# A change to a kernel

A Trainium2 kernel in raw Bass. Each change is traced through the code before it is run; then its result is given, and at the end why.

## The inputs

From the reference program:

~~~python
D_MODEL = 1024
BATCH = 1
SEQ = 128
DEPTH = 2
DEC_BATCH = 1
DEC_SEQ = 512
PAST_LEN = 128
GRID_W = 64
N_EVEN = (DEPTH + 1) // 2
N_ODD = DEPTH // 2
NORM_EPS = 1e-6
GDN_HEADS = 4
GDN_DK = 128
GDN_DV = 128
GDN_CONV_W = 5
GDN_CHUNK = 64
HY_CH = 512
HY_ORDER = 2
HY_CONV_W = 3
HY_EMB = 33
HY_BANDS = (HY_EMB - 1) // 2
HY_FILTER_HIDDEN = 64
HY_DECAY_TARGET = 1e-2
HY_SHORT_DECAY_PCT = 0.3
HY_LONG_DECAY_PCT = 1.5
GQA_HEADS = 4
GQA_KV_HEADS = 2
GQA_HEAD_DIM = 128
MLA_HEADS = 4
MLA_Q_RANK = 256
MLA_KV_RANK = 128
MLA_NOPE_DIM = 128
MLA_ROPE_DIM = 64
MLA_V_DIM = 128
ROPE_THETA = 10000.0
Q_BLOCK = 128
GDN_QK_W = GDN_HEADS * GDN_DK
GDN_W = GDN_HEADS * GDN_DV
EVEN_SPLITS = (GDN_QK_W, GDN_QK_W, GDN_W, 2 * GDN_HEADS, 2 * GDN_HEADS, GDN_W, HY_CH, HY_CH, HY_CH, HY_CH)
EVEN_IN = sum(EVEN_SPLITS)
EVEN_MIX = GDN_W + HY_CH
GQA_W = GQA_HEADS * GQA_HEAD_DIM
GQA_KV_W = GQA_KV_HEADS * GQA_HEAD_DIM
MLA_W = MLA_HEADS * MLA_V_DIM
ODD_IN = sum(ODD_SPLITS)
~~~

The reference program's inputs, by name, type and shape:

~~~text
x_prompt: float32 [1, 128, 1024]
x_sample: float32 [1, 512, 1024]
state_gdn_fwd: float32 [1, 1, 4, 128, 128]
state_gdn_bwd: float32 [1, 1, 4, 128, 128]
cache_gqa_k: float32 [1, 1, 128, 2, 128]
cache_gqa_v: float32 [1, 1, 128, 2, 128]
cache_mla_ckv: float32 [1, 1, 128, 128]
cache_mla_kpe: float32 [1, 1, 128, 64]
c: float32 [1, 1024]
c_ctx: float32 [1024]
mod_w: float32 [2, 1024, 3072]
mod_b: float32 [2, 3072]
pre_norm_g: float32 [2, 1024]
post_norm_g: float32 [2, 1024]
even_in_w: float32 [1, 1024, 4112]
gdn_conv_w: float32 [1, 5, 1536]
gdn_a_log: float32 [1, 2, 4]
gdn_dt_bias: float32 [1, 2, 4]
gdn_norm_g: float32 [1, 128]
hyena_conv_w: float32 [1, 3, 1536]
hyena_conv_b: float32 [1, 1536]
hyena_ffn_w1: float32 [1, 33, 64]
hyena_ffn_b1: float32 [1, 64]
hyena_ffn_w2: float32 [1, 64, 64]
hyena_ffn_b2: float32 [1, 64]
hyena_ffn_w3: float32 [1, 64, 2048]
hyena_sin_freq: float32 [1, 2, 64]
hyena_bias: float32 [1, 2, 512]
even_out_w: float32 [1, 1024, 1024]
odd_in_w: float32 [1, 1024, 2496]
gqa_q_norm_g: float32 [1, 128]
gqa_k_norm_g: float32 [1, 128]
mla_q_norm_g: float32 [1, 256]
mla_q_up: float32 [1, 256, 768]
mla_kv_norm_g: float32 [1, 128]
mla_kv_up: float32 [1, 128, 1024]
odd_out_w: float32 [1, 1024, 1024]
~~~

## The kernel

This version passes the check below. Parts that the changes do not touch are left out, as marked.

~~~python
import math
from contextlib import ExitStack
import numpy as np
import concourse.bass as bass
from concourse import mybir
F32 = mybir.dt.float32
I32 = mybir.dt.int32
ALU = mybir.AluOpType
ACT = mybir.ActivationFunctionType
AXX = mybir.AxisListType.X
P = 128
D = 1024
KD = D // P
LS, LP = 512, 128
NT = (LS + LP) // P
TS = LS // P
TP = TS
TOK = LS + LP
H = 4
CH = 512
EPS = 1e-6
BANKS = 8
Q0, K0, V0, AB0, ZG0, HV0, HX10, HX20, HG0 = 0, 512, 1024, 1536, 1552, 2064, 2576, 3088, 3600
GQ0, GK0, GG0, MQ0, MG0 = 0, 512, 1024, 1536, 1984
RQ, RKV, ROPE = 256, 128, 64
WC = 256
WSLOTS = 3
ZPAD = TOK + 8
CMW = TOK + 4
CMP = LS + 4
BASE = 16
LEVELS = [16, 32, 64]
GROUPS = [[0, 1], [2, 3, 4]]
CHAINS = [2 * len(g) for g in GROUPS]
EARLY = [(0, j) for j in range(8)]
LATE = [(1, j) for j in range(8)] + [(0, j) for j in range(8, 12)]
LAST = [(1, j) for j in range(8, 12)]
def row(which):
    return ("row%d.%d" % which, 1)
def col(which):
    return ("col%d.%d" % which, 1)
def with_two(name, n):
    return [(name, 3), row(LATE[n]), col(LATE[n]), row(LATE[n + 1]), col(LATE[n + 1])]
SPEC_PAIRS = [("spec%d" % n, 2) for n in range(12)]
FILLS = [("film", 2), ("vectors", 2), ("film2", 2), ("filt0", 2 * NT), row((0, 0)), ("filt1", 2 * NT),
         col((0, 0)), row((0, 1)), row((0, 2))] \
    + SPEC_PAIRS[0:2] + [col((0, 1)), col((0, 2)), row((0, 3))] + SPEC_PAIRS[2:4] + [col((0, 3)), row((0, 4))] \
    + SPEC_PAIRS[4:6] + [col((0, 4)), row((0, 5))] + SPEC_PAIRS[6:8] + [col((0, 5)), row((0, 6))] \
    + SPEC_PAIRS[8:10] + [col((0, 6)), row((0, 7))] + SPEC_PAIRS[10:12] + [col((0, 7))] \
    + [("hT0", 2 * NT)] + with_two("hv0", 0) + with_two("hv1", 2) + with_two("hx10", 4) + [("tr_hv", NT)] \
    + with_two("hx11", 6) + with_two("hx20", 8) \
    + [("tr_hx", NT), ("fft0", 10), ("hx21", 3), ("hg0", 3), ("fft0_back", 5), ("ab", 1), ("fft1", 10), ("hg1", 3),
       ("in_q0", 3), ("fft1_back", 5)] + with_two("in_q1", 10) + [
         ("in_k0", 3), ("cumsum", 1), ("tr_q", NT), ("in_k1", 3), ("in_v0", 3), ("tr_k", NT),
         ("sums01", 4), ("in_v1", 3), ("back", 2 * NT), ("keys01", 4), ("sums23", 4), ("in_z1", 3), ("sums4", 2),
         ("tr_v", NT),
         ("inv0", CHAINS[0]), ("inv0_0", 3 * CHAINS[0]), ("keys2", 2), ("inv0_1", 3 * CHAINS[0]), ("keys3", 2),
         ("inv0_2", 3 * CHAINS[0]), ("keys4", 2), ("in_z0", 3),
         ("inv1", CHAINS[1]), ("inv1_0", 3 * CHAINS[1]), ("inv1_1", 3 * CHAINS[1]), ("inv1_2", 3 * CHAINS[1]),
         ("scan", 10 * NT),
         ("gate0", 4), ("tr_o", NT), ("out0", 4 * NT),
         row(LAST[0]), row(LAST[1]), ("hT1.0", 2), row(LAST[2]), ("hT1.1", 2), row(LAST[3]), ("hT1.2", 6),
         col(LAST[0]), col(LAST[1]), col(LAST[2]), col(LAST[3]), ("in_tm", 6 * NT), ("in_g", 12), ("tr_att", 3 * NT + 1),
         ("q_nope", 5), ("q_pe", NT), ("k_nope", 6), ("v_up", NT + 1), ("tr_qpe", NT),
         ("att", 8 * 11 + 2 * 3 + 4), ("out1", 4 * NT)]
UNITS = [("sample", 0), ("sample", 1), ("sample", 2), ("sample", 3), ("prompt", 0),
         ("sample", 4), ("sample", 5), ("sample", 6), ("sample", 7), ("prompt", 4)]
def fill_starts(fills):
    start, at = {}, 0
    for name, n in fills:
        start[name] = at
        at += n
    return start
GATE_UNITS = (4, 6)
def unit_fills(at):
    table = [None] * len(UNITS)
    order = [("s", 0), ("s", 1)]
    for u in range(len(UNITS)):
        order += [("t", u)] + ([("s", u + 2)] if u + 2 < len(UNITS) else []) + [("p", u)]
    for kind, u in order:
        n = {"s": 5, "t": 5, "p": 1}[kind] if UNITS[u][0] == "sample" else 1
        table[u] = dict(table[u] or {}, **{kind: at})
        at += n
        if kind == "p" and u in GATE_UNITS:
            table[u]["g"] = at
            at += 2
    return table
def inverse_fills(start):
    sums = {0: start["sums01"], 1: start["sums01"] + 2, 2: start["sums23"], 3: start["sums23"] + 2,
            4: start["sums4"]}
    keys = {0: start["keys01"], 1: start["keys01"] + 2, 2: start["keys2"], 3: start["keys3"], 4: start["keys4"]}
    groups = []
    for n, tiles in enumerate(GROUPS):
        groups.append({"tiles": tiles, "chains": [(t, d) for t in tiles for d in range(2)], "T1": start[f"inv{n}"],
                       "levels": [start[f"inv{n}_{l}"] for l in range(len(LEVELS))]})
    return groups, sums, keys
SCAN = [TP, 0, 1, 2, 3]
NORM_ORDER = [TP, 1, 2, 0, 3]
def constants():
    f32 = np.float32
    out = {}
    out["k_ident"] = np.eye(P, dtype=f32)
    e, c = np.arange(P)[:, None], np.arange(P)[None, :]
    out["k_masks"] = np.concatenate([e <= c, e < c, e >= c, e > c], axis=1).astype(f32)
    lvl = [(e // BASE == c // BASE).astype(f32), (e % BASE == c[:, 0:BASE]).astype(f32),
           (e // BASE % 2 == 0).astype(f32), (e // BASE % 2 == 1).astype(f32), np.zeros((P, 14), f32)]
    for d in range(2):
        for b in LEVELS:
            cols = np.arange(P).reshape(-1, 2, b)[:, d, :].reshape(1, -1)
            rows = np.arange(P)[:, None]
            lvl.append(((rows // (2 * b) == cols // (2 * b)) & ((rows // b) % 2 == 1 - d)).astype(f32))
    out["k_levels"] = np.concatenate(lvl, axis=1)
    n = LS
# ... lines 114 to 144 left out
    for width in (128, ROPE):
        r = width // 2
        half = r // 2
        inv = (10000.0 ** (-np.arange(half, dtype=f32) * 2.0 / r)).astype(f32)
        cs, sn = [], []
        for where in (pos // 64, pos % 64):
            a = (where.astype(f32)[:, None] * inv[None, :]).astype(f32)
            cs += [np.cos(a), np.cos(a)]
            sn += [-np.sin(a), np.sin(a)]
# ... lines 154 to 156 left out
def program(nc, a, out, consts):
    start = fill_starts(FILLS)
    ctx = ExitStack()
    with ctx:
        def sb(name, shape, dt=F32):
            return ctx.enter_context(nc.sbuf_tensor(name, shape, dt))
        def sem(name):
            return ctx.enter_context(nc.semaphore(name))
        ps = ctx.enter_context(nc.psum_tensor("ps", [P, BANKS, 512], F32))
        ctx.enter_context(nc.allow_non_contiguous_dma("small parameter vectors"))
        hT = sb("hT", [P, KD, TOK])
# ... lines 168 to 193 left out
        def view(at, *shape):
            n = int(np.prod(shape))
            v = phase[:, at:at + n]
            if len(shape) == 1:
                return v
            names = "abcd"[:len(shape)]
            return v.rearrange(f"p ({' '.join(names)}) -> p {' '.join(names)}",
                               **{k: s for k, s in zip(names, shape)})
# ... lines 202 to 227 left out
        YP = xreg[:, 0:NT * 512].rearrange("p (t n) -> p t n", t=NT)
        YQ = xreg[:, NT * 512:2 * NT * 512].rearrange("p (t n) -> p t n", t=NT)
# ... lines 230 to 232 left out
        Uinv = view(12800, 2 * NT, 512)
        intraT = view(17920, 2 * NT, 512)
        o_acc = view(23040, NT, 512)
        levels = view(25616, 160 + 2 * 64 * len(LEVELS))
# ... lines 237 to 243 left out
        def two(ap):
            return ap.rearrange("p (d n) -> p d n", d=2)
        Tinv = [two(view(n, 1024)) for n in (0, 1024)] + [two(hflat[:, n:n + 1024]) for n in (0, 1024, 2048)]
        Xl = [two(mflat[:, n:n + 512]) for n in (0, 512)] + [two(hflat[:, n:n + 512]) for n in (3072, 3584, 4096)]
        wall = wring[:, :, :, :].rearrange("p s k c -> p (s k c)")
        LT = [two(wall[:, n:n + 1024]) for n in (0, 1024, 2048, 3072)] + [two(xs[:, 4128:5152])]
        TH = [H * len(g) for g in GROUPS]
# ... lines 251 to 256 left out
        def spread(n, e):
            v = xs[:, 2048 + 192 * e:2240 + 192 * e] if e < 10 else view(27408 + 192 * (e - 10), 192)
            return v[:, 0:BASE * TH[n]].rearrange("p (h c) -> p h c", h=TH[n])
        gm0 = [two(xs[:, n:n + 1024]) for n in (2048, 3072)]
        rr, vn, S, Sp = dec[0], dec[1], gm0[0], gm0[1]
# ... lines 262 to 276 left out
        probT = [view(7936, NT, 512), view(10496, NT, 512)]
        GE, BE, CS, EG, NEG, TOT, KDF, GL, T0, T1, T3 = range(11)
        bank_full = [sem(f"bank_full{b}") for b in range(BANKS)]
        bank_free = [sem(f"bank_free{b}") for b in range(BANKS)]
# ... lines 281 to 319 left out
        Ysum_ready = sem("Ysum_ready")
        YQ_ready = sem("YQ_ready")
        hy_done = sem("hy_done")
        g_chain = sem("g_chain")
        g_act = sem("g_act")
        g_ready = sem("g_ready")
        o_zero = sem("o_zero")
        scal_ready = sem("scal_ready")
        sq2_ready = sem("sq2_ready")
        ss_ready = sem("ss_ready")
        rinv_ready = sem("rinv_ready")
        normed = sem("normed")
        expd = sem("expd")
        masked = sem("masked")
        U1_ready = sem("U1_ready")
        kd_ready = sem("kd_ready")
        S_ready = sem("S_ready")
        osq_ready = sem("osq_ready")
        oss_ready = sem("oss_ready")
        orstd_ready = sem("orstd_ready")
        on_ready = sem("on_ready")
        diag_ready = sem("diag_ready")
        ysq_ready = sem("ysq_ready")
        yrstd_ready = sem("yrstd_ready")
        x_ready = sem("x_ready")
        z_ready = sem("z_ready")
        osum_ready = sem("osum_ready")
        oinv_ready = sem("oinv_ready")
        onorm_ready = sem("onorm_ready")
        qpe_ready = sem("qpe_ready")
        cache_out = sem("cache_out")
# ... lines 351 to 360 left out
        turned_f = [start["hT0"] + n for n in range(2 * NT)], \
            [start["hT1.%d" % min(n // 2, 2)] + (n % 2 if n < 4 else n - 4) for n in range(2 * NT)]
        inv_groups, sum_f, key_f = inverse_fills(start)
        units = unit_fills(start["att"])
        last_tr = [g["levels"][-1] + 3 * len(g["chains"]) - 1 for g in inv_groups]
        def bank(f):
            return ps[:, f % BANKS, :]
        def wait_full(eng, f):
            eng.wait_ge(bank_full[f % BANKS], f // BANKS + 1)
        def wait_free(eng, f):
            if f >= BANKS:
                eng.wait_ge(bank_free[f % BANKS], f // BANKS)
        def wait_drained(eng, f):
            eng.wait_ge(bank_free[f % BANKS], f // BANKS + 1)
        def full(f):
            return bank_full[f % BANKS]
        def free(f):
            return bank_free[f % BANKS]
        def wchunk(i):
            return wring[:, slot_of[i], :, :]
        def wait_chunk(eng, i):
            eng.wait_ge(w_landed[slot_of[i]], 16 * (slot_of[:i].count(slot_of[i]) + 1))
        def toks(t):
            return slice(t * P, t * P + P)
        def cols(t):
            return slice(t * P, t * P + P) if t < TS else slice(CMP, CMP + P)
        def halves(ap, b):
            return ap.rearrange("p (h n two b) -> p h n two b", h=H, two=2, b=b)
        def chunk_list():
# ... lines 390 to 392 left out
            def modulation_chunk(which):
                return (mod[which[0]], WC * which[1], WC, row_f[which])
# ... lines 395 to 397 left out
            for n, f in enumerate(hy_rows):
                lst.append((even, columns[n], WC, f + 2))
                if n < 5:
                    lst += [late.pop(0), late.pop(0)]
            for half, f in enumerate(hy_gates):
                lst.append((even, HG0 + WC * half, WC, f + 2))
            for j, f in enumerate(qkv_f):
                lst.append((even, (Q0, K0, V0)[j // 2] + WC * (j % 2), WC, f + 2))
                if j == 1:
                    lst += late
            lst.append((even, ZG0 + WC, WC, start["in_z1"] + 2))
            lst.append((even, ZG0, WC, start["in_z0"] + 2))
            for j in range(4):
                lst.append((a["even_out_w"][0], WC * j, WC, start["out0"] + NT * j + NT - 1))
            lst += [modulation_chunk(which) for which in LAST]
            for n, c0 in enumerate((GQ0, GQ0 + WC, GK0, GK0 + WC, MQ0, MQ0 + WC)):
                lst.append((odd, c0, WC if n < 5 else RKV + ROPE, start["in_tm"] + NT * n + NT - 1))
            for j, c0 in enumerate((GG0, GG0 + WC, MG0, MG0 + WC)):
                lst.append((odd, c0, WC, start["in_g"] + 3 * j + 2))
            for j in range(4):
                lst.append((a["odd_out_w"][0], WC * j, WC, start["out1"] + NT * j + NT - 1))
            return lst
        chunks = chunk_list()
# ... lines 421 to 423 left out
        z1_at = chunk_of[start["in_z1"] + 2]
        slot_of = [i % WSLOTS for i in range(len(EARLY))]
        evens = 0
        for _, _, _, last in chunks[len(EARLY):z1_at - 4]:
# ... lines 428 to 445 left out
            def load_chunk(i):
                w, c0, n, last = chunks[i]
                if last == start["out0"] + NT - 1:
                    wait_full(sp, last_tr[-1])
                earlier = [n_ for n_ in range(i) if slot_of[n_] == slot_of[i]]
                if earlier:
                    wait_full(sp, chunks[earlier[-1]][3])
                sp.dma_start(wchunk(i)[:, :, 0:n], w[:, c0:c0 + n].rearrange("(k p) n -> p k n", p=P))\
                  .then_inc(w_landed[slot_of[i]], 16)
# ... lines 455 to 476 left out
        def _(pool):
            steps = [0]
            def chained(ins):
                steps[0] += 1
                ins.then_inc(pool_step, 1)
                pool.wait_ge(pool_step, steps[0])
# ... lines 483 to 508 left out
            def inverse_roots(dst, src, n, ready):
                chained(nc.gpsimd.tensor_scalar(src, src, 1.0 / n, EPS, ALU.mult, ALU.add))
                nc.gpsimd.tensor_tensor(dst, src, eps[:, 2:3].broadcast_to([P, src.shape[1]]), ALU.pow)\
                    .then_inc(ready, 1)
# ... lines 513 to 522 left out
            pool.wait_ge(hy_done, 5)
            pool.dma_start(levels, consts["k_levels"]).then_inc(gdn_in, 16)
            for n, src in enumerate((q_tm, k_tm)):
                for t in range(NT):
# ... lines 527 to 543 left out
            pool.wait_ge(g_act, 2)
            pool.wait_ge(U1_ready, 2 * NT)
            def root_heads(n):
                pool.wait_ge(oss_ready, n + 1)
                st = slice(4 * NORM_ORDER[n], 4 * NORM_ORDER[n] + 4)
                inverse_roots(stat[:, 1, st], stat[:, 0, st], P, orstd_ready)
# ... lines 550 to 621 left out
        def _(act):
            steps = [0]
            def chained(ins):
                steps[0] += 1
                ins.then_inc(act_step, 1)
                act.wait_ge(act_step, steps[0])
            def square_x(layer, t):
                if layer == 0:
                    act.wait_ge(x_in, 32)
                else:
                    act.wait_ge(x_ready, t + 1)
                if t >= 1 or layer == 1:
                    act.wait_ge(sq_ready, NT * layer + t)
                nc.scalar.activation(sqs_l[layer], x[:, t, :], ACT.Square, accum_out=stat[:, 0, t:t + 1])\
                    .then_inc(sq_ready, 1)
# ... lines 637 to 646 left out
            def take_sine(layer):
                act.wait_ge(arg_ready, layer + 1)
                nc.scalar.activation(h2, h2, ACT.Sin).then_inc(sin_ready, 1)
            def take_modulation_rows(which):
                for group in (EARLY, LATE):
                    if which in group[2:]:
                        wait_full(act, col_f[group[group.index(which) - 2]])
                f = row_f[which]
                wait_full(act, f)
                nc.scalar.activation(rows_at[which], bank(f)[:, 0:WC], ACT.Copy).then_inc(free(f), 1)
# ... lines 657 to 669 left out
            def take_even(f, dst):
                wait_full(act, f)
                nc.scalar.activation(dst, bank(f), ACT.Copy).then_inc(free(f), 1)
            def scale_x(t):
                act.wait_ge(rstd_ready, t + 1)
                nc.scalar.activation(x[:, t, :], x[:, t, :], ACT.Copy, scale=stat[:, 1, t:t + 1])\
                    .then_inc(xn_ready, 1)
            act.wait_ge(taps_ready, 4)
            for o in range(2):
# ... lines 679 to 713 left out
                else:
                    scale_x(4)
            def modulate_x(layer, tiles):
                for t in tiles:
                    f = turned_f[layer][2 * t]
                    wait_full(act, f)
                    if t == 0:
                        act.wait_ge(acol_ready, layer + 1)
                    for k in range(4):
                        c = 0 if t < TS else 1
                        ins = nc.scalar.activation(hT[:, k, toks(t)], bank(f)[:, k * P:k * P + P],
                                                   ACT.Identity, bias=modc_l[layer][:, k, c:c + 1],
                                                   scale=acol_l[layer][:, k, c:c + 1])
                    ins.then_inc(free(f), 1)
            modulate_x(0, range(NT))
            def take_gates(f, m0):
                for m in range(2):
                    wait_full(act, f + m)
                    nc.scalar.activation(mix[:, m0 + m, 0:LS], bank(f + m), ACT.Silu).then_inc(free(f + m), 1)
                wait_full(act, f + 2)
                nc.scalar.activation(mix[:, m0:m0 + 2, LS:TOK],
                                     bank(f + 2)[:, 0:2 * P].rearrange("p (m n) -> p m n", m=2), ACT.Silu)\
                    .then_inc(free(f + 2), 1)
# ... lines 737 to 752 left out
            def take_turned(f0, dst):
                for t in range(NT):
                    wait_full(act, f0 + t)
                    nc.scalar.activation(dst[:, t, :], bank(f0 + t), ACT.Copy).then_inc(free(f0 + t), 1)
# ... lines 757 to 769 left out
            act.wait_ge(ab_in, 48)
            chained(nc.scalar.activation(gsm[:, T1, :, :], gsm[:, T1, :, :], ACT.Exp))
            nc.scalar.activation(gsm[:, T1, :, :], gsm[:, T1, :, :], ACT.Ln, bias=1.0)
            nc.scalar.activation(alog, alog, ACT.Exp)
            nc.scalar.activation(gsm[:, BE, :, :], ab[:, :, 8:16], ACT.Exp, scale=-1.0).then_inc(g_act, 1)
            def silu_rows(dst, n):
                for m in range(4):
                    act.wait_ge(conv_ready, n + m + 1)
                    nc.scalar.activation(dst[:, m, :], dst[:, m, :], ACT.Silu).then_inc(cm_ready, 1)
# ... lines 779 to 811 left out
            take_rows(qkv_f[5], 11)
            for t in range(NT):
                for n, dst in enumerate((qT, kT)):
                    f = start["back"] + 2 * t + n
                    wait_full(act, f)
                    nc.scalar.activation(dst[:, :, toks(t)], bank(f).rearrange("p (h c) -> p h c", h=H), ACT.Copy)\
                        .then_inc(free(f), 1)
            for t in (2, 3):
                take_decays(t)
            silu_rows(v_cm, 20)
            take_gates(start["in_z1"], 2)
            take_decays(4)
            take_turned(start["tr_v"], v_tm)
            for n, g in enumerate(inv_groups):
                chains, nch = g["chains"], len(g["chains"])
                for m, (t, d) in enumerate(chains):
                    f = g["T1"] + m
                    wait_full(act, f)
                    nc.scalar.activation(Tinv[t][:, d, :], bank(f), ACT.Copy).then_inc(free(f), 1)
                for l in range(len(LEVELS)):
                    for m, (t, d) in enumerate(chains):
                        f = g["levels"][l] + 2 * nch + m
                        wait_full(act, f)
                        nc.scalar.activation(Uinv[:, 2 * t + d, :], bank(f), ACT.Copy).then_inc(free(f), 1)
                if n == 0:
                    take_gates(start["in_z0"], 0)
            wait_drained(act, last_tr[-1])
            for d, nm in enumerate(("state_gdn_fwd", "state_gdn_bwd")):
                act.dma_start(S[:, d, :].rearrange("p (h v) -> p h v", h=H),
                              a[nm][0, 0].rearrange("h k v -> k h v")).then_inc(state_in, 16)
            def square_heads(n):
                t = NORM_ORDER[n]
                step = {TP: 0, 1: 3, 2: 3, 0: 4, 3: 4}[t]
                wait_drained(act, start["scan"] + 10 * step + 9)
                if n >= 2:
                    act.wait_ge(oss_ready, n - 1)
                nc.scalar.activation(pflat[:, (n % 2) * 512:(n % 2) * 512 + 512], o_acc[:, t, :], ACT.Square)\
                    .then_inc(osq_ready, 1)
            for n in range(NT):
                square_heads(n)
            def take_gate_rows(f0, n, layer):
                for i in range(n, n + 2):
                    f = f0 + i - n
                    wait_full(act, f)
                    nc.scalar.activation(gb_l[layer][:, i // 2, (i % 2) * 512:(i % 2) * 512 + 512], bank(f), ACT.Copy)\
                        .then_inc(free(f), 1)
# ... lines 858 to 980 left out
            def take_probT(u):
                kind, h = UNITS[u]
                for k in range(5 if kind == "sample" else 1):
                    f = units[u]["t"] + k
                    wait_full(act, f)
                    nc.scalar.activation(probT[u % 2][:, k, :], bank(f), ACT.Copy).then_inc(free(f), 1)
# ... lines 987 to 996 left out
        def _(pe):
            def mm(o, l, r, first=True, last=True):
                return nc.tensor.matmul(o, l, r, start=first, stop=last)
            idn = ident[:, :]
            def keep_busy(f, n):
                wait_free(pe, f)
                for _ in range(n):
                    mm(bank(f), idn, masks[:, :])
            def spread_gates(f0, ns, diag, ready):
                pe.wait_ge(diag_ready, ready)
                for i, n in enumerate(ns):
                    f = f0 + i
                    wait_free(pe, f)
                    for k in range(4):
                        ins = mm(bank(f)[:, k * P:k * P + P], ones, diag[:, 4 * (n % (diag.shape[1] // 4)) + k, :])
                    ins.then_inc(full(f), 1)
            def gather_modulation(which):
                f = row_f[which]
                wait_free(pe, f)
                pe.wait_ge(scond_ready, 2)
                i = chunk_of[f]
                wait_chunk(pe, i)
                for k in range(KD):
                    q = 32 * (k % 4)
                    ins = nc.tensor.matmul(bank(f)[q:q + 32, 0:WC], scond[:, k, :], wchunk(i)[:, k, :],
                                           start=k < 4, stop=k >= 4, tile_position=(0, q))
                ins.then_inc(full(f), 1)
            def turn_modulation(which):
                f = col_f[which]
                wait_free(pe, f)
                wait_drained(pe, row_f[which])
                for m in range(2):
                    ins = nc.tensor.transpose(bank(f)[:, m * P:m * P + P], rows_at[which][:, m * P:m * P + P], idn)
                ins.then_inc(full(f), 1)
# ... lines 1031 to 1106 left out
            def project_cm(f, pair=()):
# ... lines 1108 to 1110 left out
                for m in range(2):
# ... lines 1112 to 1117 left out
                    if m == 0 and pair:
                        gather_modulation(pair[0])
                        waiting.append(pair[0])
                wait_free(pe, f + 2)
                for m in range(2):
# ... lines 1123 to 1126 left out
                if pair:
                    gather_modulation(pair[1])
                    waiting.append(pair[1])
            def turn4(f, src):
                wait_free(pe, f)
                for h in range(H):
                    ins = nc.tensor.transpose(bank(f)[:, h * P:h * P + P], src(h), idn)
                ins.then_inc(full(f), 1)
# ... lines 1135 to 1137 left out
            def parity_cols(t):
                at = 2 * P * (t % 2) + t // 2
                return slice(at, at + 2 * P - 1, 2) if t < TS else cols(t)
            def turn_hyena(n):
                pe.wait_ge(conv_ready, 4 * n + 4)
                for t in range(NT):
                    turn4(tr_hy[n] + t, lambda m: cm[:, n, m, parity_cols(t)])
# ... lines 1145 to 1151 left out
            for o in range(2):
# ... lines 1153 to 1178 left out
                Y = [[YP[:, 0, :], YP[:, 1, :], Ydiff[:, 2, :], Ydiff[:, 3, :]],
# ... lines 1180 to 1216 left out
            def project_qkv(j):
                project_cm(qkv_f[j], LATE[10:12] if j == 1 else ())
            def sum_decays(t):
                for d in range(2):
                    f = sum_f[t] + d
                    wait_free(pe, f)
                    for h in range(H):
                        ins = mm(bank(f)[:, h * P:h * P + P],
                                 gsm[:, GE, t, 4 * d + h:4 * d + h + 1].broadcast_to([P, P]),
                                 masks[:, 2 * d * P:2 * d * P + P])
                    ins.then_inc(full(f), 1)
            def key_products(t):
                for m, other in enumerate((kT, qT)):
                    f = key_f[t] + m
                    wait_free(pe, f)
                    for h in range(H):
                        ins = mm(bank(f)[:, h * P:h * P + P], kT[:, h, toks(t)], other[:, h, toks(t)])
                    ins.then_inc(full(f), 1)
            def turn_cm(f0, src, ready):
                pe.wait_ge(cm_ready, ready)
                for t in range(NT):
                    turn4(f0 + t, lambda m: src[:, m, cols(t)])
            project_qkv(1)
            project_qkv(2)
# ... lines 1241 to 1251 left out
            turn_cm(start["tr_k"], cm[:, 1, :, :], 8)
            keep_busy(sum_f[0], 5)
            sum_decays(0)
            sum_decays(1)
            project_qkv(5)
            keep_busy(start["back"], 4)
            for t in range(NT):
                for n, src in enumerate((q_tm, k_tm)):
                    pe.wait_ge(normed, 2 * t + n + 1)
                    turn4(start["back"] + 2 * t + n, lambda h: src[:, t, h * P:h * P + P])
            for t in (0, 1):
                wait_drained(pe, start["back"] + 2 * t + 1)
                key_products(t)
            sum_decays(2)
            sum_decays(3)
            project_cm(start["in_z1"])
            sum_decays(4)
            keep_busy(start["tr_v"], 2)
            turn_cm(start["tr_v"], v_cm, 12)
            wait_drained(pe, start["back"] + 2 * NT - 1)
            for g in inv_groups:
                chains, nch = g["chains"], len(g["chains"])
                keep_busy(g["T1"], 5 if g is inv_groups[1] else 3)
                for n, (t, d) in enumerate(chains):
                    pe.wait_ge(U1_ready, 2 * t + d + 1)
                    turn4(g["T1"] + n, lambda h: Uinv[:, 2 * t + d, h * P:h * P + P])
                for l, b in enumerate(LEVELS):
                    fl = g["levels"][l]
                    for n, (t, d) in enumerate(chains):
                        wait_drained(pe, g["T1"] + n if l == 0 else g["levels"][l - 1] + nch + n)
                        wait_free(pe, fl + n)
                        Tv = halves(Tinv[t][:, d, :], b)
                        for h in range(H):
                            ins = mm(bank(fl + n)[:, h * 64:h * 64 + 64], LT[t][:, d, h * P:h * P + P],
                                     Tv[:, h, :, d, :])
                        ins.then_inc(full(fl + n), 1)
                    for n, (t, d) in enumerate(chains):
                        if l > 0:
                            wait_drained(pe, g["levels"][l - 1] + 2 * nch + n)
                        wait_drained(pe, fl + n)
                        wait_free(pe, fl + nch + n)
                        for h in range(H):
                            ins = mm(bank(fl + nch + n)[:, h * 64:h * 64 + 64],
                                     Uinv[:, 2 * t + d, h * P:h * P + P], Xl[t][:, d, h * 64:h * 64 + 64])
                        ins.then_inc(full(fl + nch + n), 1)
                    for n, (t, d) in enumerate(chains):
                        wait_drained(pe, fl + nch + n)
                        turn4(fl + 2 * nch + n, lambda h: Tinv[t][:, d, h * P:h * P + P])
                    if g is inv_groups[0]:
                        key_products(GROUPS[1][l])
                if g is inv_groups[0]:
                    project_cm(start["in_z0"])
            wait_drained(pe, last_tr[-1])
            for i, s in enumerate(SCAN):
                fs = start["scan"] + 10 * i
                St = Sp if s == TP else S
                tt = [s, s if s == TP else TS - 1 - s]
                for d in range(2):
                    if i > 1:
                        wait_drained(pe, fs - 4 + d)
                    elif d == 0:
                        pe.wait_ge(S_ready, 1)
                        if i == 1:
# ... lines 1315 to 1325 left out
                for d in range(2):
                    wait_drained(pe, fs + d)
                    wait_free(pe, fs + 4 + d)
                    for h in range(H):
                        ins = mm(bank(fs + 4 + d)[:, h * P:h * P + P], Uinv[:, 2 * tt[d] + d, h * P:h * P + P],
                                 rr[:, d, h * P:h * P + P])
                    ins.then_inc(full(fs + 4 + d), 1)
# ... lines 1333 to 1347 left out
            for n, t in enumerate(NORM_ORDER):
                keep_busy(start["tr_o"] + n, 1)
                pe.wait_ge(on_ready, n + 1)
                turn4(start["tr_o"] + n, lambda h: o_acc[:, t, h * P:h * P + P])
            def project_out(base):
                for j in range(4):
                    i = chunk_of[base + NT * j + NT - 1]
                    wait_chunk(pe, i)
                    for t in range(NT):
                        f = base + NT * j + t
                        wait_free(pe, f)
                        for k in range(KD):
                            ins = mm(bank(f)[:, 0:WC], mix[:, k, toks(t)], wchunk(i)[:, k, :], k == 0, k == KD - 1)
                        ins.then_inc(full(f), 1)
            pe.wait_ge(hy_done, 5)
            wait_drained(pe, start["tr_o"] + NT - 1)
            project_out(start["out0"])
            turn_x(1, lambda t: xn[:, t, :])
            for which in LAST:
                turn_modulation(which)
# ... lines 1368 to 1383 left out
            for t in range(NT + 1):
                f = start["tr_att"] + 3 * t
                if t < NT:
                    pe.wait_ge(onorm_ready, t + 1)
                    turn4(f, lambda h: ztm[:, t, h // 2, (h % 2) * P:(h % 2) * P + P])
                    turn4(f + 1, lambda h: ztm[:, t, 2 + h // 2, (h % 2) * P:(h % 2) * P + P])
                    wait_free(pe, f + 2)
# ... lines 1391 to 1448 left out
                def product(o, h, q, keys):
                    if h < 4:
                        return mm(o, oq[:, h, q], ok[:, h // 2, keys])
                    mm(o, qnT[:, h - 4, q], knT[:, h - 4, keys], True, False)
                    return mm(o, qpT[:, h - 4, q], kpT[:, keys], False, True)
# ... lines 1454 to 1466 left out
            def turn_probabilities(u):
                kind, h0 = UNITS[u]
                f = units[u]["t"]
                if u == 0:
                    keep_busy(f, 5)
                pe.wait_ge(prob_ready, 4 * u + 4)
                n = 5 if kind == "sample" else 1
                for k in range(n):
                    turn4(f + k, lambda g: prob[u % 2][:, g, k * P:k * P + P])
# ... lines 1476 to 1481 left out
                def vals(h, t):
                    return v_all[:, t, (h // 2) * P:(h // 2) * P + P] if h < 4 else vm[:, t, (h - 4) * P:(h - 3) * P]
# ... lines 1484 to 1505 left out
        def _(dve):
            steps = [0]
            def chained(ins):
                steps[0] += 1
                ins.then_inc(dve_step, 1)
                dve.wait_ge(dve_step, steps[0])
            tt, ts, stt = nc.vector.tensor_tensor, nc.vector.tensor_scalar, nc.vector.scalar_tensor_tensor
            def heads(ap):
                return ap.rearrange("p (h c) -> p h c", h=H)
            def mark(ins):
                steps[0] += 1
                ins.then_inc(dve_step, 1)
                return steps[0]
# ... lines 1519 to 1537 left out
            nc.vector.memset(h2[64:128, 0:1], 0.0)
            nc.vector.memset(h2[64:128, LS:LS + 1], 0.0).then_inc(h2_ready, 1)
            def take_modulation(which):
                layer, j = which
                f = col_f[which]
                to = modc_l[layer][:, 2 * j:2 * j + 2, :]
                wait_full(dve, f)
                nc.vector.tensor_reduce(to, bank(f)[:, 0:2 * P].rearrange("p (m q c) -> p m c q", m=2, q=4)[:, :, 0:2, :],
                                        AXX, ALU.add).then_inc(free(f), 1)
                wait_drained(dve, f)
                tt(to, to, vec1[:, 24 * layer + 2 * j:24 * layer + 2 * j + 2].unsqueeze(2).broadcast_to([P, 2, 2]),
                   ALU.add).then_inc(mod_ready, 1)
                modulated.append(which)
                dve.wait_ge(mod_ready, len(modulated))
            modulated = []
            dve.wait_ge(window_in, 16 * 3)
# ... lines 1554 to 1566 left out
            def scale_factors(layer):
                stt(acol_l[layer][:, :, :], modc_l[layer][:, 8:16, :], 1.0,
                    vec1[:, 48 + 8 * layer:56 + 8 * layer].unsqueeze(2).broadcast_to([P, KD, 2]),
                    ALU.add, ALU.mult).then_inc(acol_ready, 1)
            def gate_factors(layer):
                tt(gcol_l[layer][:, :, :], modc_l[layer][:, 16:24, :],
                   vec1[:, 64 + 8 * layer:72 + 8 * layer].unsqueeze(2).broadcast_to([P, KD, 2]),
                   ALU.mult).then_inc(acol_ready, 1)
            def take_spectra(fs, p, q, mid=None):
# ... lines 1576 to 1587 left out
                tt(q[:, 0, :], q[:, 0, :], bank(o_q), ALU.add).then_inc(free(o_q), 1)
            def pair(tiles, kt):
                return tiles[:, kt:kt + 3:2, :]
            for n in range(12):
# ... lines 1592 to 1599 left out
            scale_factors(0)
            nc.vector.memset(pad[:, :, :], 0.0).then_inc(pad_zero, 1)
            def modulate_x(layer):
                for t in range(NT):
                    f = turned_f[layer][2 * t + 1]
                    wait_full(dve, f)
                    for k in range(4, KD):
                        c = 0 if t < TS else 1
                        ins = ts(hT[:, k, toks(t)], bank(f)[:, (k - 4) * P:(k - 4) * P + P],
                                 acol_l[layer][:, k, c:c + 1], modc_l[layer][:, k, c:c + 1], ALU.mult, ALU.add)
                    ins.then_inc(free(f), 1)
# ... lines 1611 to 1627 left out
            def convolve_hyena(n):
                convolve(hy_rows[n], 3, 60 + 4 * (n // 2), 96 + 4 * (n // 2),
                         (cm[:, 0, :, :], cm[:, 1, :, :], hy_x2)[n // 2], 2 * (n % 2))
# ... lines 1631 to 1707 left out
            chained(ts(gsm[:, T1, :, :], gsm[:, T0, :, :], -1.0, None, ALU.mult))
            tt(gsm[:, T1, :, :], gsm[:, T0, :, :], gsm[:, T1, :, :], ALU.min).then_inc(g_chain, 1)
            dve.wait_ge(g_act, 1)
            chained(stt(gsm[:, GE, :, :], gsm[:, T0, :, :], 0.0, gsm[:, T1, :, :], ALU.max, ALU.add))
            stt(gsm[:, GE, :, :], gsm[:, GE, :, :], -1.0, alog.unsqueeze(1).broadcast_to([P, NT, 8]),
                ALU.mult, ALU.mult).then_inc(g_ready, 1)
            chained(ts(gsm[:, BE, :, :], gsm[:, BE, :, :], 1.0, None, ALU.add))
            chained(nc.vector.reciprocal(gsm[:, BE, :, :], gsm[:, BE, :, :]))
            def convolve_qkv(j):
                convolve(qkv_f[j], 5, 4 * (j // 2), None,
                         (cm[:, 0, :, :], cm[:, 1, :, :], v_cm)[j // 2], 2 * (j % 2))
            def sum_heads(n):
                for t in range(NT):
                    i = NT * n + t
                    dve.wait_ge(sq2_ready, i + 1)
                    dst = stat[:, 0, 4 * t:4 * t + 4] if n == 0 else gsm[:, T3, t, 0:4]
                    nc.vector.tensor_reduce(dst, heads(mflat[:, (i % 2) * 512:(i % 2) * 512 + 512]), AXX, ALU.add)\
                        .then_inc(ss_ready, 1)
            convolve_qkv(0)
# ... lines 1727 to 1733 left out
            for d in range(2):
                nc.vector.tensor_copy(gsm[:, CS, :, 4 * d:4 * d + 4],
                                      bank(f)[:, 20 * d:20 * d + 20].rearrange("p (t h) -> p t h", t=NT))
            nc.vector.tensor_copy(gsm[:, TOT, :, :], bank(f)[:, 40:80].rearrange("p (t h) -> p t h", t=NT))\
                .then_inc(free(f), 1)
            wait_drained(dve, f)
# ... lines 1740 to 1753 left out
            def take_keys(t):
                f = key_f[t]
                wait_full(dve, f)
                for d in range(2):
                    dve.wait_ge(masked, 2 * t + d + 1)
                    for h in range(H):
                        ins = stt(LT[t][:, d, h * P:h * P + P], bank(f)[:, h * P:h * P + P],
                                  gsm[:, BE, t, 4 * d + h:4 * d + h + 1], intraT[:, 2 * t + d, h * P:h * P + P],
                                  ALU.mult, ALU.mult)
                ins.then_inc(free(f), 1)
                wait_full(dve, f + 1)
                wait_drained(dve, f)
                for d in range(2):
                    iv = intraT[:, 2 * t + d, :]
                    ins = tt(iv, bank(f + 1), iv, ALU.mult)
                ins.then_inc(free(f + 1), 1)
            def invert_blocks(n):
                tiles, th = GROUPS[n], TH[n]
                for i, t in enumerate(tiles):
                    wait_drained(dve, key_f[t])
                    for q in range(0, P, 32):
# ... lines 1775 to 1778 left out
                chained(stt(near[n], strip[n][:, :, 0:BASE], low_half, near[n], ALU.mult, ALU.add))
                ins = nc.vector.tensor_copy(bases[n], unit16.unsqueeze(1).broadcast_to([P, 2 * th, BASE]))
                for e in range(BASE):
                    ins = nc.vector.stream_shuffle(spread(n, e), near[n], [e] * BASE + [BASE + e] * BASE)
                done = [mark(ins)] * 2
                for s_ in range(BASE - 1):
                    made = []
                    for d in range(2):
                        e = s_ if d == 0 else BASE - 1 - s_
                        later = slice(e + 1, BASE) if d == 0 else slice(0, e)
                        w = BASE - 1 - s_
                        dve.wait_ge(dve_step, done[d])
                        made.append(mark(tt(part[n][d][:, :, 0:w], base[n][d][:, :, e:e + 1].broadcast_to([P, th, w]),
                                            spread(n, e)[:, :, later], ALU.mult)))
                    for d in range(2):
                        e = s_ if d == 0 else BASE - 1 - s_
                        later = slice(e + 1, BASE) if d == 0 else slice(0, e)
                        w = BASE - 1 - s_
                        dve.wait_ge(dve_step, made[d])
                        done[d] = mark(tt(base[n][d][:, :, later], base[n][d][:, :, later], part[n][d][:, :, 0:w],
                                          ALU.subtract))
                dve.wait_ge(dve_step, done[1])
                for i, t in enumerate(tiles):
                    for d in range(2):
                        tt(Uinv[:, 2 * t + d, :].rearrange("p (h k c) -> p h k c", h=H, c=BASE),
                           base[n][d][:, H * i:H * i + H, :].unsqueeze(2).broadcast_to([P, H, P // BASE, BASE]),
                           block_mask.rearrange("p (k c) -> p k c", c=BASE).unsqueeze(1)
                           .broadcast_to([P, H, P // BASE, BASE]), ALU.mult).then_inc(U1_ready, 1)
            def merge_level(g, l):
                chains, nch = g["chains"], len(g["chains"])
                fl, b = g["levels"][l], LEVELS[l]
                for m, (t, d) in enumerate(chains):
                    wait_full(dve, fl + m)
                    at = 160 + 64 * (len(LEVELS) * d + l)
                    stt(Xl[t][:, d, :].rearrange("p (h c) -> p h c", h=H),
                        bank(fl + m)[:, 0:256].rearrange("p (h c) -> p h c", h=H), -1.0,
                        levels[:, at:at + 64].unsqueeze(1).broadcast_to([P, H, 64]), ALU.mult, ALU.mult)\
                        .then_inc(free(fl + m), 1)
                for m, (t, d) in enumerate(chains):
                    f = fl + nch + m
                    wait_full(dve, f)
                    Tv = halves(Tinv[t][:, d, :], b)[:, :, :, d, :]
                    tt(Tv, Tv, bank(f)[:, 0:256].rearrange("p (h n b) -> p h n b", h=H, b=b), ALU.add)\
                        .then_inc(free(f), 1)
            dve.wait_ge(gdn_in, 16)
            for t in GROUPS[0]:
                take_keys(t)
            invert_blocks(0)
            for l in range(len(LEVELS)):
                merge_level(inv_groups[0], l)
                take_keys(GROUPS[1][l])
            invert_blocks(1)
            for l in range(len(LEVELS)):
                merge_level(inv_groups[1], l)
            wait_full(dve, last_tr[-1])
            nc.vector.memset(Sp[:, :, :], 0.0).then_inc(S_ready, 1)
            dve.wait_ge(S_ready, 1)
            dve.wait_ge(o_zero, 1)
            def sum_squares(n):
                dve.wait_ge(osq_ready, n + 1)
                st = slice(4 * NORM_ORDER[n], 4 * NORM_ORDER[n] + 4)
                nc.vector.tensor_reduce(stat[:, 0, st], heads(pflat[:, (n % 2) * 512:(n % 2) * 512 + 512]), AXX,
                                        ALU.add).then_inc(oss_ready, 1)
            def norm_heads(n):
                t = NORM_ORDER[n]
                dve.wait_ge(orstd_ready, n + 1)
                tt(heads(o_acc[:, t, :]), heads(o_acc[:, t, :]),
                   stat[:, 1, 4 * t:4 * t + 4].unsqueeze(2).broadcast_to([P, H, P]), ALU.mult).then_inc(on_ready, 1)
# ... lines 1847 to 1852 left out
                def sc(which, d, h):
                    return gsm[:, which, tl[d], 4 * d + h:4 * d + h + 1]
# ... lines 1855 to 1903 left out
            def post_norm(layer, t):
                dve.wait_ge(yrstd_ready, NT * layer + t + 1)
                chained(stt(y[:, t, :], y[:, t, :], yst[:, 1, t:t + 1], gb_l[layer][:, 0 if t < TS else 1, :],
                            ALU.mult, ALU.mult))
                tt(x[:, t, :], x[:, t, :], y[:, t, :], ALU.add).then_inc(x_ready, 1)
# ... lines 1909 to 1928 left out
                def split(ap, heads_):
                    return ap.rearrange("p (h a two b) -> p h a two b", h=heads_, a=2, two=2, b=b)
                def table(ap, i):
                    return ap.rearrange("p (a two b) -> p a two b", a=2, two=2, b=b)[:, :, i, :]\
                        .unsqueeze(1).broadcast_to([P, n, 2, b])
# ... lines 1934 to 1955 left out
            for t in range(NT):
                f = start["tr_att"] + 3 * t
                wait_full(dve, f)
                nc.vector.tensor_copy(oq[:, :, toks(t)], heads(bank(f))).then_inc(free(f), 1)
            for t in range(TS):
                wait_drained(dve, start["q_pe"] + t)
# ... lines 1962 to 1993 left out
            def gate_output(u):
                kind, h = UNITS[u]
                f = units[u]["p"]
                wait_full(dve, f)
                if kind == "sample":
                    tt(mix[:, h, 0:LS], bank(f), mix[:, h, 0:LS], ALU.mult).then_inc(free(f), 1)
                else:
                    tt(mix[:, h:h + 4, LS:TOK], heads(bank(f)), mix[:, h:h + 4, LS:TOK], ALU.mult).then_inc(free(f), 1)
# ... lines 2002 to 2012 left out
_INS = ['x_prompt', 'x_sample', 'state_gdn_fwd', 'state_gdn_bwd', 'cache_gqa_k', 'cache_gqa_v', 'cache_mla_ckv',
# ... lines 2014 to 2017 left out
_OUTS = [('y_prompt', (1, LP, D)), ('y_sample', (1, LS, D)), ('new_gdn_fwd', (1, 1, H, P, P)),
         ('new_gdn_bwd', (1, 1, H, P, P)), ('new_gqa_k', (1, 1, LP, 2, P)), ('new_gqa_v', (1, 1, LP, 2, P)),
         ('new_mla_ckv', (1, 1, LP, RKV)), ('new_mla_kpe', (1, 1, LP, ROPE))]
def kernel(**inputs):
# ... lines 2022 to 2025 left out
    for name in _INS:
        v = np.ascontiguousarray(inputs[name])
        arrays[f"in_{name}"] = v
        ins[name] = nc.dram_tensor(f"in_{name}", v.shape, mybir.dt.from_np(v.dtype), kind="ExternalInput").ap()
    for name, v in constants().items():
        arrays[name] = v
        tables[name] = nc.dram_tensor(name, v.shape, F32, kind="ExternalInput").ap()
    for name, shape in _OUTS:
        outs[name] = nc.dram_tensor(f"out_{name}", shape, F32, kind="ExternalOutput").ap()
# ... lines 2035 to 2038 left out
~~~

## The check

Each version is built for the chip and then run in the instruction-level simulator with its race detector on. The run must end, and the outputs must be finite and agree with the reference within bounds. A version can fail by a data race, a semaphore race, a deadlock, NaN or inf, wrong values, a read of memory that it has not written, or a refusal by the build. The simulator fills memory that was never written with NaN and refuses most reads of bytes that still belong to an earlier tile.

## Change 1, to the kernel above

~~~diff
--- before.py
+++ after.py
@@ -54,9 +54,9 @@
          ("in_k0", 3), ("cumsum", 1), ("tr_q", NT), ("in_k1", 3), ("in_v0", 3), ("tr_k", NT),
          ("sums01", 4), ("in_v1", 3), ("back", 2 * NT), ("keys01", 4), ("sums23", 4), ("in_z1", 3), ("sums4", 2),
          ("tr_v", NT),
-         ("inv0", CHAINS[0]), ("inv0_0", 3 * CHAINS[0]), ("keys2", 2), ("inv0_1", 3 * CHAINS[0]), ("keys3", 2),
+         ("inv0_0", 2 * CHAINS[0]), ("keys2", 2), ("inv0_1", 3 * CHAINS[0]), ("keys3", 2),
          ("inv0_2", 3 * CHAINS[0]), ("keys4", 2), ("in_z0", 3),
-         ("inv1", CHAINS[1]), ("inv1_0", 3 * CHAINS[1]), ("inv1_1", 3 * CHAINS[1]), ("inv1_2", 3 * CHAINS[1]),
+         ("inv1_0", 2 * CHAINS[1]), ("inv1_1", 3 * CHAINS[1]), ("inv1_2", 3 * CHAINS[1]),
          ("scan", 10 * NT),
          ("gate0", 4), ("tr_o", NT), ("out0", 4 * NT),
          row(LAST[0]), row(LAST[1]), ("hT1.0", 2), row(LAST[2]), ("hT1.1", 2), row(LAST[3]), ("hT1.2", 6),
@@ -91,8 +91,7 @@
     keys = {0: start["keys01"], 1: start["keys01"] + 2, 2: start["keys2"], 3: start["keys3"], 4: start["keys4"]}
     groups = []
     for n, tiles in enumerate(GROUPS):
-        groups.append({"tiles": tiles, "chains": [(t, d) for t in tiles for d in range(2)], "T1": start[f"inv{n}"],
-                       "levels": [start[f"inv{n}_{l}"] for l in range(len(LEVELS))]})
+        groups.append({"tiles": tiles, "chains": [(t, d) for t in tiles for d in range(2)], "levels": [start[f"inv{n}_{l}"] for l in range(len(LEVELS))]})
     return groups, sums, keys
 SCAN = [TP, 0, 1, 2, 3]
 NORM_ORDER = [TP, 1, 2, 0, 3]
@@ -332,6 +331,8 @@
         expd = sem("expd")
         masked = sem("masked")
         U1_ready = sem("U1_ready")
+        T1_ready = sem("T1_ready")
+        U2_ready = sem("U2_ready")
         kd_ready = sem("kd_ready")
         S_ready = sem("S_ready")
         osq_ready = sem("osq_ready")
@@ -824,11 +825,7 @@
             take_turned(start["tr_v"], v_tm)
             for n, g in enumerate(inv_groups):
                 chains, nch = g["chains"], len(g["chains"])
-                for m, (t, d) in enumerate(chains):
-                    f = g["T1"] + m
-                    wait_full(act, f)
-                    nc.scalar.activation(Tinv[t][:, d, :], bank(f), ACT.Copy).then_inc(free(f), 1)
-                for l in range(len(LEVELS)):
+                for l in range(1, len(LEVELS)):
                     for m, (t, d) in enumerate(chains):
                         f = g["levels"][l] + 2 * nch + m
                         wait_full(act, f)
@@ -1271,14 +1268,14 @@
             wait_drained(pe, start["back"] + 2 * NT - 1)
             for g in inv_groups:
                 chains, nch = g["chains"], len(g["chains"])
-                keep_busy(g["T1"], 5 if g is inv_groups[1] else 3)
-                for n, (t, d) in enumerate(chains):
-                    pe.wait_ge(U1_ready, 2 * t + d + 1)
-                    turn4(g["T1"] + n, lambda h: Uinv[:, 2 * t + d, h * P:h * P + P])
+                keep_busy(g["levels"][0], 5 if g is inv_groups[1] else 3)
                 for l, b in enumerate(LEVELS):
                     fl = g["levels"][l]
                     for n, (t, d) in enumerate(chains):
-                        wait_drained(pe, g["T1"] + n if l == 0 else g["levels"][l - 1] + nch + n)
+                        if l == 0:
+                            pe.wait_ge(T1_ready, 2 * t + d + 1)
+                        else:
+                            wait_drained(pe, g["levels"][l - 1] + nch + n)
                         wait_free(pe, fl + n)
                         Tv = halves(Tinv[t][:, d, :], b)
                         for h in range(H):
@@ -1286,7 +1283,9 @@
                                      Tv[:, h, :, d, :])
                         ins.then_inc(full(fl + n), 1)
                     for n, (t, d) in enumerate(chains):
-                        if l > 0:
+                        if l == 1:
+                            pe.wait_ge(U2_ready, 2 * t + d + 1)
+                        elif l > 1:
                             wait_drained(pe, g["levels"][l - 1] + 2 * nch + n)
                         wait_drained(pe, fl + n)
                         wait_free(pe, fl + nch + n)
@@ -1294,7 +1293,7 @@
                             ins = mm(bank(fl + nch + n)[:, h * 64:h * 64 + 64],
                                      Uinv[:, 2 * t + d, h * P:h * P + P], Xl[t][:, d, h * 64:h * 64 + 64])
                         ins.then_inc(full(fl + nch + n), 1)
-                    for n, (t, d) in enumerate(chains):
+                    for n, (t, d) in enumerate(chains if l > 0 else ()):
                         wait_drained(pe, fl + nch + n)
                         turn4(fl + 2 * nch + n, lambda h: Tinv[t][:, d, h * P:h * P + P])
                     if g is inv_groups[0]:
@@ -1798,12 +1797,16 @@
                         done[d] = mark(tt(base[n][d][:, :, later], base[n][d][:, :, later], part[n][d][:, :, 0:w],
                                           ALU.subtract))
                 dve.wait_ge(dve_step, done[1])
+                if n == 1:
+                    wait_full(dve, start["in_z0"] + 2)
                 for i, t in enumerate(tiles):
                     for d in range(2):
                         tt(Uinv[:, 2 * t + d, :].rearrange("p (h k c) -> p h k c", h=H, c=BASE),
                            base[n][d][:, H * i:H * i + H, :].unsqueeze(2).broadcast_to([P, H, P // BASE, BASE]),
                            block_mask.rearrange("p (k c) -> p k c", c=BASE).unsqueeze(1)
                            .broadcast_to([P, H, P // BASE, BASE]), ALU.mult).then_inc(U1_ready, 1)
+                        dve.wait_ge(U1_ready, 2 * t + d + 1)
+                        nc.vector.transpose(Tinv[t][:, d, :], Uinv[:, 2 * t + d, :]).then_inc(T1_ready, 1)
             def merge_level(g, l):
                 chains, nch = g["chains"], len(g["chains"])
                 fl, b = g["levels"][l], LEVELS[l]
@@ -1820,6 +1823,9 @@
                     Tv = halves(Tinv[t][:, d, :], b)[:, :, :, d, :]
                     tt(Tv, Tv, bank(f)[:, 0:256].rearrange("p (h n b) -> p h n b", h=H, b=b), ALU.add)\
                         .then_inc(free(f), 1)
+                    if l == 0:
+                        wait_drained(dve, f)
+                        nc.vector.transpose(Uinv[:, 2 * t + d, :], Tinv[t][:, d, :]).then_inc(U2_ready, 1)
             dve.wait_ge(gdn_in, 16)
             for t in GROUPS[0]:
                 take_keys(t)
~~~

### Trace

1. Diff inventory.
 - FILLS: `inv0`, `inv1` go; `inv0_0` is 2*4=8, `inv1_0` is 2*6=12.
 - `inverse_fills`: the key `T1` goes.
 - New semaphores `T1_ready`, `U2_ready`.
 - ACT: the Tinv copies go, and its Uinv copies run for l=1,2 only.
 - PE: the T1 transposes and level-0 turn4 go; waits move to the new semaphores; `keep_busy` uses `levels[0]`.
 - DVE: `wait_full` on in_z0+2 for group 1; a transpose Uinv to Tinv; at level 0 a transpose Tinv to Uinv.

2. Fill numbers. Call the start of `inv0_0` F. Level 0 uses F..F+3 and F+4..F+7, keys2 is F+8..F+9, `inv0_1` is F+10..F+21. PE issues the same order: four, four, `key_products(2)`, level 1. Group 1 uses G..G+5 and G+6..G+11, then `inv1_1`. Every one of these has one full and one free: the first set is drained by the Xl `stt`, the second by the `tt` add. Levels 1 and 2 still have `3 * CHAINS`, with ACT draining +2*nch. `last_tr` uses `levels[-1] + 3 * len(chains) - 1`, still a real turn4. No count is left over.

3. Later banks move by 8 after group 0 and by 20 in all, so by 4 modulo 8. Printed users go through `bank(f)`, `full(f)`, `free(f)`, which take the modulus. Scores, maxima and values are partly left out, so a hard-wired bank pair there cannot be tested.

4. Bank waits at the entry. Before F stand in_z1 (3), sums4 (2), tr_v (5), so F's predecessor is in_z1+2, drained by ACT's `take_gates(start["in_z1"], 2)`, which does not depend on the inverse. `keep_busy(F, 3)` writes all 512 columns with no increment, then the level-0 matmuls overwrite columns 0:256 with start=True. Does a reader see the leftover? The Xl `stt` reads `[:, 0:256]` only.

5. Is a DVE transpose the right operation? The Trainium skill, on the Vector engine, says it transposes 32x32 blocks independently, not the whole 128x128. After `invert_blocks` Uinv is base times `block_mask`, which is nonzero only where e//16 == c//16. Every 16-block lies inside a diagonal 32-block, and each head starts at a multiple of 128 columns, so the blockwise result in place equals the full transpose. At level 0, b=16 merges pairs of 16-blocks into diagonal 32-blocks; `Tv` updates alternate 16-column strips and the `levels` mask confines rows to the same 32-group. The second transpose is again exact. For b=32 it would fail, and levels 1 and 2 keep turn4 on PE. The operands are fp32 [128, 512] in SBUF, both starting at partition 0, both sizes multiples of 32.

6. DVE read after write, first transpose. The same-engine hazard is real by the skill's DRAIN warning. `.then_inc(U1_ready, 1)` followed by `dve.wait_ge(U1_ready, 2 * t + d + 1)`: group 0 waits 1,2,3,4; group 1 starts at t=2 with 5 and ends at t=4, d=1 with 10. DVE is the only printed incrementer, so each value names one instruction. Pool's wait for 10 is still reached.

7. PE level 0. The wait `T1_ready >= 2t+d+1` gives 1..4 and 5..10, matching increments in the same order. PE reads Tinv as moving data, then Uinv as stationary data. Is U covered without a U1 wait? DVE issued the T transpose only after waiting for that U write, so T1_ready covers both. LT: the U1 write comes after take_keys in DVE order, and `invert_blocks` waits `wait_drained(dve, key_f[t])`, which covers the LT writes.

8. Second transpose. DVE waits `wait_full(dve, f)` with f=F+4+m, which means PE has finished reading Uinv and Xl for that chain. The add increments free(f), and `wait_drained(dve, f)` holds the transpose until Tinv is written. Writing Uinv is therefore ordered after both the PE read and the Tinv add. PE at l=1 waits U2_ready 1..4 (5..10 in group 1) before the product with Uinv; its first level-1 product waits `levels[0] + nch + n` drained. DVE's level-1 Tinv update waits a full that follows U2_ready, so it cannot overtake the transpose's read. ACT's level-1 write of Uinv waits a transpose fill issued after that product.

9. Possible cycle at group 0. PE at keys2 (F+8) needs F drained: the Xl loop does this. PE at F+10..F+13 needs F+2..F+5 drained: `merge_level(…,0)` does this before `take_keys(2)`. PE at F+16 needs F+8 drained, which is `take_keys(2)`, before level 1 on DVE. None of these bank waits needs anything later from DVE, so none of them stops the queue.

10. Group 1 targets: Tinv[2..4] are `hflat` 0..3071, and hT is still the operand of `project_cm(in_z0)`. The ACT copies used to come after `take_gates(start["in_z0"], 0)`; now DVE could run ahead. The added `wait_full(dve, start["in_z0"] + 2)` covers it: this is the last fill of that projection, and matmuls complete in order by the TensorE page. Can it hang? DVE has already done all group-0 merges and keys 2, 3, 4, so PE reaches in_z0; ACT drains its transposes. Chunk z0's load depends on earlier fills alone. No cycle.

11. Group 0 targets: Tinv[0..1] are phase columns 0..2047. These writes formerly followed PE's tr_v turns and ACT's `take_turned`; now they follow `take_keys(1)` only. That wait (keys01+3 full) orders all `back` transposes, issued earlier on PE, but not tr_v. If q_tm lies there it is dead; if v_cm lay there it would race. Lines 202 to 227 are left out, so this stays open. The same holds for `base`: if it shared bytes with Tinv, the interleaved transpose would damage the next tile's input; lines 251 to 256 are left out.

12. Other dependants of the removed blocks. Xl[0..1] in mflat are overwritten by `take_gates(in_z0)` only after ACT has waited for group 0's level-2 transposes, still present. SP's reload of the wring waits `last_tr[-1]`, which still follows all LT reads. The Sp memset waits the same fill. Two more semaphores stay, by the printed names, below the 256 on the core, of which some are reserved.

13. Weighing. The riskiest new access is DVE's write of Tinv[2..4] over hT, ordered by `wait_full(dve, start["in_z0"] + 2)`. The second is the Uinv overwrite, ordered by `wait_full(dve, f)`. The values argument holds for b=16 precisely. What remains is the unseen home of phase columns 0..2047 and the inversion scratch, where a data race would be the first failure. The printed lines point to a pass.

Verdict before the run: it passes the check (chance of passing: 77 in 100).

### Result

The version passed the check. It also gave the right result on a Trainium2 chip.

## Why change 1 passed

A near version failed with a data race:

~~~text
RaceCondition: Single-core race (core 0)
WRITE(hT) without proper synchronization with prior op READ(hT) which is PE instruction #1296, but this WRITE is only synchronized with PE instructions through #1287.
Prior Instruction I-3385 :  PE Matmult wait:S[bank_free1]>=33 out=[dt.float32@ps_set+512:[[4096, 128], [1, 512]]] in=[dt.float32@hT_set:[[5120, 128], [1, 512]], dt.float32@wring_set+4224:[[6144, 128], [1, 128]]] start_tensor_calc=True stop_tensor_calc=False tile_size=(128, 128) tile_position=(0, 0) 
[cut]
~~~

From that version to this one:

~~~diff
--- before.py
+++ after.py
@@ -1798,4 +1798,6 @@
                                           ALU.subtract))
                 dve.wait_ge(dve_step, done[1])
+                if n == 1:
+                    wait_full(dve, start["in_z0"] + 2)
                 for i, t in enumerate(tiles):
                     for d in range(2):
~~~

The riskiest new access is `nc.vector.transpose(Tinv[t][:, d, :], Uinv[:, 2 * t + d, :])` for tiles 2 to 4, because `Tinv[2]` to `Tinv[4]` lie in `hflat` columns 0 to 3071. PE still reads hT there in `project_cm(start["in_z0"])`. Before the change, ACT wrote these tiles after PE's T1 transposes, which PE issued behind that projection. Now DVE writes them, and `wait_full(dve, start["in_z0"] + 2)` restores the order.

The near version lacks only that wait. Recounting FILLS puts `in_z0` at fills 264 to 266. Fill 265 is bank 1 with a free count of 33, which matches the message's `ps_set+512` and `bank_free1>=33`. PE #1296 is therefore in the projection's second fill. The sync reaches #1287, eight matmuls (KD) before the one ahead of #1296, so likely the last key product, which `take_keys(4)` waits for. The message does not name the writer; likely it is the transpose into `Tinv[2][:, 0, :]`.

By the TensorE page matmuls complete in order, so the last fill covers all hT reads of the projection. The values hold because the Vector page's 32x32 block transpose equals a full one while only diagonal 32-blocks are nonzero, and levels 1 and 2 keep PE's transpose.

The trace in hindsight. The forecast was right. Step 10 decided it: it named the hT overlay and the added `wait_full`, and the near version's race confirms it. Step 5 carried the values. The recount bears out F's predecessor `in_z1+2` and the shift of 20 fills. Step 11 rested on left-out lines, the home of phase columns 0 to 2047 and of the inversion scratch; the clean race check and right outputs settle that doubt for the simulator, and the chip gave right values. Step 3's doubt about hard-wired banks is settled the same way.

To carry over. When a write moves to an engine that can run ahead, find who last reads the overlaid bytes and check for a wait on that reader's last fill. When a full transpose becomes a VectorE one, check that all nonzeros lie in diagonal 32x32 blocks.
